# A change to a kernel

A Trainium2 kernel in raw Bass. Each change is traced through the code before it is run; then its result is given, and at the end why.

## The inputs

From the reference program:

~~~python
D_MODEL = 1024
BATCH = 1
SEQ = 512
DEPTH = 2
N_BRANCHES = 4
BRANCH_WIDTH = D_MODEL // 4
HEAD_DIM = 64
N_HEADS = BRANCH_WIDTH // HEAD_DIM
HGRN_CHUNK = 64
IDX_HEADS = 8
IDX_DIM = 32
TOPK_MAX = 256
Q_BLOCK = 128
ROPE_THETA = 10000.0
RWKV_W_LORA = 32
RWKV_A_LORA = 32
RWKV_V_LORA = 32
RWKV_G_LORA = 64
RWKV_COLS = 3 * BRANCH_WIDTH + RWKV_W_LORA + RWKV_A_LORA + RWKV_G_LORA
D_FF = 4 * D_MODEL
NORM_EPS = 1e-6
RWKV_GN_EPS = 64e-5
MASK_VALUE = -1e30
COL_SIZES = (
    BRANCH_WIDTH, BRANCH_WIDTH, BRANCH_WIDTH, BRANCH_WIDTH,
    BRANCH_WIDTH, BRANCH_WIDTH, BRANCH_WIDTH,
    IDX_HEADS * IDX_DIM, IDX_DIM, IDX_HEADS,
    RWKV_COLS,
    BRANCH_WIDTH, BRANCH_WIDTH, BRANCH_WIDTH, N_HEADS,
    N_BRANCHES * D_MODEL,
)
IN_COLS = sum(COL_SIZES)
kernel_name = 'hybrid_gated_hgrn2_dsa_rwkv7_fox'
F32 = jnp.float32
_drawn_inputs = setup_inputs
def setup_inputs(seed: int = 0) -> dict:
    key = jax.random.key(seed)
    ks = jax.random.split(key, 32)
    W = BRANCH_WIDTH
    def nrm(k, shape, scale):
        return scale * jax.random.normal(k, shape, F32)
    def gain(k, n):
        return 1.0 + nrm(k, (DEPTH, n), 0.02)
    return {
        'x': nrm(ks[0], (BATCH, SEQ, D_MODEL), 1.0),
        'norm_mix_pre': gain(ks[1], D_MODEL),
        'norm_mix_post': gain(ks[2], D_MODEL),
        'norm_mlp_pre': gain(ks[3], D_MODEL),
        'norm_mlp_post': gain(ks[4], D_MODEL),
        'w_in': nrm(ks[5], (DEPTH, D_MODEL, IN_COLS), D_MODEL ** -0.5),
        'w_branch': nrm(ks[6], (DEPTH, N_BRANCHES, W, D_MODEL), W ** -0.5),
        'w_out': nrm(ks[7], (DEPTH, D_MODEL, D_MODEL), D_MODEL ** -0.5),
        'hgrn_lb_logits': nrm(ks[8], (DEPTH, W), 1.0),
        'hgrn_norm_w': gain(ks[9], HEAD_DIM),
        'fox_f_bias': 2.0 + nrm(ks[10], (DEPTH, N_HEADS), 0.5),
        'rwkv_mu': jax.random.uniform(ks[11], (DEPTH, RWKV_COLS), F32),
        'rwkv_w0': -3.0 + nrm(ks[12], (DEPTH, W), 1.0),
        'rwkv_w2': nrm(ks[13], (DEPTH, RWKV_W_LORA, W), 0.5 * RWKV_W_LORA ** -0.5),
        'rwkv_a0': nrm(ks[14], (DEPTH, W), 0.5),
        'rwkv_a2': nrm(ks[15], (DEPTH, RWKV_A_LORA, W), RWKV_A_LORA ** -0.5),
        'rwkv_g2': nrm(ks[16], (DEPTH, RWKV_G_LORA, W), RWKV_G_LORA ** -0.5),
        'rwkv_k_k': 0.85 + nrm(ks[17], (DEPTH, W), 0.05),
        'rwkv_k_a': 1.0 + nrm(ks[18], (DEPTH, W), 0.05),
        'rwkv_r_k': nrm(ks[19], (DEPTH, N_HEADS, HEAD_DIM), 0.1),
        'rwkv_ln_w': gain(ks[20], W),
        'rwkv_ln_b': nrm(ks[21], (DEPTH, W), 0.02),
        'rwkv_v0': nrm(ks[22], (DEPTH - 1, W), 0.5),
        'rwkv_v1': nrm(ks[23], (DEPTH - 1, W, RWKV_V_LORA), W ** -0.5),
        'rwkv_v2': nrm(ks[24], (DEPTH - 1, RWKV_V_LORA, W), RWKV_V_LORA ** -0.5),
        'w_up': nrm(ks[25], (DEPTH, D_MODEL, D_FF), D_MODEL ** -0.5),
        'w_down': nrm(ks[26], (DEPTH, D_FF, D_MODEL), D_FF ** -0.5),
    }
def setup_inputs(seed=0):
    import zlib
    import numpy as np
    out = dict(_drawn_inputs(seed))
    spreads = {}
    factors = {'norm_mlp_pre': 2.72,
     'norm_mlp_post': 2.907,
     'hgrn_norm_w': 13.517,
     'rwkv_ln_w': 19.107,
     'rwkv_ln_b': 18.539,
     'norm_mix_post': 2.749,
     'fox_f_bias': 5.521,
     'rwkv_r_k': 4.058}
    for name, (base, spread) in spreads.items():
        noise = np.random.default_rng([zlib.crc32(name.encode()), seed]).standard_normal(out[name].shape)
        drawn = base * np.exp(spread * noise) if base else spread * noise
        out[name] = jnp.asarray(drawn.astype(out[name].dtype))
    for name, factor in factors.items():
        out[name] = (out[name] * factor).astype(out[name].dtype)
    return out
~~~

## The kernel

This version passes the check below. Parts that the changes do not touch are left out, as marked.

~~~python
import numpy as np
import concourse.bass as bass
from concourse import mybir
from contextlib import ExitStack
LAYERS, T, D = 2, 512, 1024
P = 128
KT = D // P
W = D // 4
HD = 64
H = W // HD
NT = T // P
FT = W // P
IH, IDIM, TOPK = 8, 32, min(256, T // 4)
# ... lines 14 to 19 left out
SLOTS, AHEAD = 4, 3
# ... lines 21 to 30 left out
UNIT = {name: (kind, "dve" if name in RAW[:3] else "act") for name, kind, _ in PROJ_A + PROJ_B + PROJ_C + PROJ_D}
UNIT.update({f"gate{n}": ("fm", "act") for n in range(4)}, out=("fm", "act"))
UNIT.update({f"branch{n}": ("br", "dve") for n in range(4)})
ORDER = [(name, 0, n) for name, _, n in PROJ_A + PROJ_B + PROJ_C]
ORDER += [("gate0", 0, 4), ("branch0", 0, 4), ("gate0", 4, 8), ("branch0", 4, 8), ("gate1", 0, 4)]
ORDER += [("branch1", 0, 4), ("gate1", 4, 8), ("branch1", 4, 8), ("dq", 0, 2), ("dk", 0, 2), ("gate2", 0, 3)]
ORDER += [("dv", 0, 2), ("gate2", 3, 4), ("branch2", 0, 4), ("gate2", 4, 8), ("branch2", 4, 8), ("gate3", 0, 4)]
ORDER += [("branch3", 0, 4), ("gate3", 4, 8), ("branch3", 4, 8), ("out", 0, KT)]
DENSE = [(name, i) + UNIT[name] for name, i0, i1 in ORDER for i in range(i0, i1)]
MLP0 = len(DENSE)
BANK0 = -MLP0 % 4
INDEX = {(n, i): k for k, (n, i, _, _) in enumerate(DENSE)}
# ... lines 43 to 45 left out
CHUNK_OF, FIRST_OF = [], []
for k, (name, i, kind, _) in enumerate(DENSE):
    if kind == "br" and i % 4:
        CHUNK_OF.append(CHUNK_OF[-1])
    else:
        CHUNK_OF.append(len(FIRST_OF))
# ... lines 52 to 56 left out
FREED_BY = [max(k for k in range(MLP0) if CHUNK_OF[k] == c) + (DENSE[FIRST_OF[c]][2:] == ("tm", "act") and DENSE[FIRST_OF[c]][1] == 0)
            for c in range(MLP_CHUNK0)] + list(range(MLP0, UNITS))
SKIPPED = (INDEX[("bq", 0)], INDEX[("bk", 0)])
assert (CHUNKS + len(SKIPPED)) % SLOTS == 0 and (MLP_CHUNK0 + len(SKIPPED)) % SLOTS == 0
SLOT = [(c + sum(CHUNK_OF[k] <= c for k in SKIPPED)) % SLOTS for c in range(CHUNKS + AHEAD + 1)]
LOADS = [SLOT[:CHUNKS].count(i) for i in range(SLOTS)]
LOADED = [SLOT[:c + 1].count(SLOT[c]) for c in range(CHUNKS)] + [LOADS[i] + 1 for i in range(AHEAD + 1)]
assert all(SLOT[CHUNK_OF[INDEX[(n, 0)]]] < SLOTS - 1 for n in ("ai", "bv", "dv"))
BEFORE = [max((b for b in range(c) if SLOT[b] == SLOT[c]), default=None) for c in range(CHUNKS)]
END, _n = [], 0
for _, _, kind, _ in DENSE:
    _n += FT if kind == "br" else KT
    END.append(_n)
def schedule():
    reach, taken, gated = {}, {}, {}
    at = 0
    def place(key, steps, limit):
        nonlocal at
        at = max(at, min(at + steps, END[INDEX[limit]]))
        reach[key], taken[key], gated[key] = at, at - TAKE_LAG, at - GATE_LAG
    def all_of(key, last):
        nonlocal at
        end = END[INDEX[last]]
        at = max(at, end)
        reach[key], taken[key], gated[key] = at, max(end, at - TAKE_LAG), max(end, at - GATE_LAG)
    all_of("A0", ("aq", 1))
    all_of("A", ("ag", 1))
    for lv in range(8):
        place(("a_level", lv), FILL["a_level"][lv], ("cl", 0))
    for c in range(NT + 1):
        place(("a_keys", c), FILL["a_keys"], ("cl", 0))
    for c in range(NT):
        place(("a_chunk", c), FILL["a_chunk"], ("cl", 0))
    for i in range(2):
        place(("a_norm", i), FILL["a_norm"], ("cl", 0))
    all_of("B", ("bv", 1))
    for r in range(7):
        place(("b_rope", r), FILL["b_rope"][r], ("branch0", KT - 1))
# ... lines 95 to 101 stand in the diff
        for n in range(2):
            place(("b_att", i, n), FILL["b_att"][n][i % 2], ("gate1", 3))
            taken[("b_att", i, n)] = held
    all_of("C", ("gate1", 3))
    place("c_start", FILL["c_start"], ("gate2", 2))
    for i in range(2):
        place(("c_prep", i), FILL["c_prep"][i], ("gate2", 2))
    for c in range(NT):
        for n in range(2):
            place(("c_mask", c, n), FILL["c_mask"], ("gate2", 2))
        for lv in range(1, 7):
            for n in range(2):
                place(("c_level", c, lv, n), FILL["c_level"][n], ("gate2", 2))
        for i in range(3):
            place(("c_out", c, i), FILL["c_out"][i], ("gate2", 2))
    for i in range(2):
        place(("c_norm", i), FILL["c_norm"], ("dv", 1))
    all_of("D", ("gate2", 3))
    for i in range(2):
        place(("d_prep", i), FILL["d_prep"], ("gate3", 3))
    taken[("d_prep", 1)] = at
    held = at
    for i in range(16):
        for n in range(2):
            place(("d_att", i, n), FILL["d_att"][n], ("gate3", 3))
# ... lines 127 to 131 left out
FILL = {"a_level": (8, 8, 8, 8, 8, 8, 8, 8), "a_keys": 2, "a_chunk": 2, "a_norm": 4, "b_rope": (8, 4, 4, 3, 3, 3, 3), "b_ix": 1, "b_topk": (5, 6),
# ... lines 133 to 144 left out
for name, n in (("ones", P), ("eps", 1), ("ident", P), ("blk", P), ("roth", P), ("roti", P), ("rep", P), ("reprot", P),
# ... lines 146 to 151 left out
def constants():
# ... lines 153 to 155 left out
    put("ident", (i == j) * 1.0)
# ... lines 157 to 190 left out
    def at(self, layer, k):
        return self.handle, layer * self.per_layer + k
    def up(self, times=1):
        self.count += times
        return self.handle, 1
def trunk_kernel(nc, x_in, wproj, wmerge, wrest, par_in, con_in, mask_in, rope_in, out):
# ... lines 197 to 201 left out
    with ctx:
# ... lines 203 to 205 left out
        def signal(name, per_layer):
            signals.append(Signal(ctx.enter_context(nc.semaphore(name)), name, per_layer))
            return signals[-1]
# ... lines 209 to 242 left out
        def C(name, lo=0, hi=P, n=P):
            return con[lo:hi, CC[name]:CC[name] + n]
# ... lines 245 to 248 left out
        def heads(ap):
            return ap.rearrange("p (h t) -> p h t", h=H)
        def over_heads(ap):
            return ap[:, None, :].to_broadcast([P, H, P])
# ... lines 253 to 260 left out
        def level(side, k):
            m = (side * len(LEVELS) + k) * P
            return over_heads(msk[:, m:m + P])
        def half(i):
            return slab[:, i // 2, (i % 2) * T:(i % 2 + 1) * T]
        c_halves = [half(i) for i in (24, 25, 26, 27, 28, 29, 31, 18, 19)]
        c_pairs = [slab[:, 12, :], slab[:, 13, :]]
        lora = par[:, NPAR:NPAR + 256]
        v1w = par[:, NPAR + 256:NPAR + 320].rearrange("p (t n) -> p t n", t=FT)
        v2w = par[0:32, NPAR + 320:NPAR + 576]
        once = ctx.enter_context(nc.semaphore("tables_loaded"))
        ones_loaded = ctx.enter_context(nc.semaphore("ones_loaded"))
        par_first = ctx.enter_context(nc.semaphore("params_first_loaded"))
        masks_loaded = ctx.enter_context(nc.semaphore("masks_loaded"))
        x_loaded = [ctx.enter_context(nc.semaphore(f"x_loaded_{i}")) for i in range(4)]
        masks_ready = ctx.enter_context(nc.semaphore("masks_ready"))
        cleared = ctx.enter_context(nc.semaphore("buffers_cleared"))
        carrier = ctx.enter_context(nc.semaphore("wait_carrier"))
        stored = ctx.enter_context(nc.semaphore("out_stored"))
        rope_in_ = signal("rope_loaded", 16)
        w_arrived = [ctx.enter_context(nc.semaphore(f"weights_arrived_{s}")) for s in range(SLOTS)]
        par_loaded = signal("params_loaded", 32)
        x_tiles = signal("x_updated", 2 * KT)
        dense_done = signal("dense_done", UNITS)
        w_hi_done = signal("weights_hi_ready", CHUNKS)
        w_split = signal("weights_split", CHUNKS)
        act_took = signal("act_took_dense", ACT0)
        dve_took = signal("dve_took_dense", DVE0 + 16 * QUARTERS)
        relu_done = signal("relu_ready", 8 * QUARTERS)
        hid_hi = signal("hidden_hi_ready", 8 * QUARTERS)
        dve_step = signal("dve_step", 175)
        act_step = signal("act_step", 7)
        squared = signal("squared", 4 * KT)
        sumsq = signal("sum_of_squares", 4)
        added = signal("squares_added", 2 * (KT - 2))
        xsummed = signal("x_squares_added", KT - 1)
        v_ready = signal("eps_term_ready", 1)
        rstd_done = signal("rstd_by_exp", 3)
        rstd_tr = signal("rstd_transposed", 1)
        rstd_col = signal("rstd_column_ready", 1)
        h_hi = signal("h_hi_ready", 2 * KT)
        h_ready = signal("h_ready", 2 * KT)
        h_raw = signal("h_normalized_raw", KT)
        h_norm_hi = signal("h_normalized_hi", KT)
        h_norm = signal("h_normalized", KT)
        a_prep = signal("a_gate_logit_ready", 1)
        a_ln = signal("a_log_gate_ready", 1)
        a_sig = signal("a_sigmoids_ready", 4)
        a_diff = signal("a_decay_exponents_ready", 7)
        a_exp = signal("a_decays_ready", 7)
        a_ops = signal("a_level_operands_ready", 8)
        a_kd = signal("a_key_exponents_ready", 1)
        a_kde = signal("a_key_decays_ready", 1)
        a_kops = signal("a_chunk_operands_ready", 1)
        a_sc = signal("a_scores_ready", 8 * NT)
        a_sc_used = signal("a_scores_taken", 8 * NT)
        a_tr = signal("a_keys_transposed", 4)
        a_tr_used = signal("a_keys_taken", 4)
# ... lines 319 to 370 left out
        c_m = signal("c_pairwise_ready", 6 * NT)
        c_mu = signal("c_pairwise_masked", 6 * NT)
        c_x1 = signal("c_inverse_started", NT)
# ... lines 374 to 379 left out
        c_u = signal("c_solution_ready", NT)
# ... lines 381 to 400 left out
        def _(sp):
# ... lines 402 to 418 left out
            with sp.Fori(0, LAYERS) as layer:
                def rows(src, per_layer, at, n=1):
                    return src[bass.ds(sp.snap(layer * per_layer + at), n)]
                for c in range(SLOTS, MLP_CHUNK0):
                    name, i, kind, _ = DENSE[FIRST_OF[c]]
                    sp.wait_ge(*dense_done.at(layer, FREED_BY[BEFORE[c]] + 1))
                    if kind == "br":
# ... lines 426 to 446 left out
        def _(pe):
# ... lines 448 to 450 left out
            with pe.Fori(0, LAYERS) as L:
# ... lines 452 to 460 left out
                def begin(d):
                    name, i, kind, _ = DENSE[d]
                    c = CHUNK_OF[d]
                    if kind == "br":
# ... lines 465 to 467 left out
                    if kind == "tm" or d == 0:
                        c += i == 0
                    if d == FIRST_OF[CHUNK_OF[d]]:
# ... lines 471 to 474 left out
                def dense(place_):
                    for s_ in range(step[0], REACH[place_]):
                        d = sum(e <= s_ for e in END)
                        name, i, kind, _ = DENSE[d]
                        k = s_ - (END[d - 1] if d else 0)
                        c = CHUNK_OF[d]
                        src = u if name in RAW or name == "out" else hn
                        if k == 0:
                            begin(d)
                        if name == "bs":
                            pe.wait_ge(*h_norm.at(L, k + 1))
                        o_ = bank(d)
                        if kind == "tm":
                            tt = 2 * i + k // 4
                            pair = SLOT[c - i]
                            for k_ in (2 * (k % 4), 2 * (k % 4) + 1):
                                ins = product3(o_[:, (tt % 2) * W:(tt % 2 + 1) * W].rearrange("p (a n) -> p a n", a=2),
                                               [h[:, k_, tt * P:(tt + 1) * P] for h in src],
                                               [w[:, pair:pair + 2, k_ * P:(k_ + 1) * P] for w in wsp], k_ == 0, k_ == KT - 1)
                        elif kind == "br":
                            ins = product3(o_[:, :], weights(c, i % 4 * FT + k), [v[:, int(name[-1]) % 2, k, :] for v in y],
                                           k == 0, k == FT - 1)
                        else:
                            ins = product3(o_[:, :], weights(c, k), [v[:, k, :] for v in src], k == 0, k == KT - 1)
                        if s_ + 1 == END[d]:
                            ins.then_inc(*dense_done.up())
                    step[0] = REACH[place_]
                def enter():
                    begin(0)
                    begin(1)
                    for k in range(KT):
# ... lines 506 to 511 left out
                        ins = mm(ps[4][:, :], C("ones"), xsq[:, k, :], start=k == 0, stop=k == KT - 1)
                    ins.then_inc(*sumsq.up())
                    step[0] = END[1]
                def norm_total(j, b, first):
                    pe.wait_ge(*added.at(L, (j + 1) // 2 * (KT - 2)))
                    mm(ps[b][:, :], C("ones"), rstd[:, :], start=first, stop=False)
                    pe.wait_ge(*squared.at(L, (j + 1) * KT))
                    mm(ps[b][:, :], C("ones"), tmp[:, (KT - 1) % 4, :], start=False, stop=True).then_inc(*sumsq.up())
                def attention(which, q, k, v, pt):
                    base = 16 * which
                    def logits(p):
# ... lines 523 to 533 left out
                        if not last:
                            for side in range(2):
                                mm(ps[4 + side][:, b * P:n], C("ident"), C("cneg"), start=False, stop=True).then_inc(*at_lg.up())
                    def transposed(i):
# ... lines 538 to 540 left out
                        for j in range(i // H + 1):
                            ins = pe.transpose(ps[6][:, j * P:(j + 1) * P], S(6 + i % 4 // 2, i % 2)[:, j * P:(j + 1) * P],
                                               C("ident"))
# ... lines 544 to 558 left out
                    for p in range(8):
                        if p + 1 < 8:
                            logits(p + 1)
                        dense(("bd"[which] + "_att", 2 * p, 0))
                        transposed(2 * p)
                        dense(("bd"[which] + "_att", 2 * p, 1))
                        if p:
                            outputs(p - 1)
                        dense(("bd"[which] + "_att", 2 * p + 1, 0))
                        transposed(2 * p + 1)
                        dense(("bd"[which] + "_att", 2 * p + 1, 1))
# ... lines 570 to 582 left out
                dense("A0")
                pe.wait_ge(once, ONCE)
                pe.wait_ge(*rstd_done.at(L, 1))
                for tt in range(NT):
                    ins = pe.transpose(ps[7][:, tt * P:(tt + 1) * P], rstd[:, tt * P:(tt + 1) * P], C("ident"))
                ins.then_inc(*rstd_tr.up())
                dense("A")
                pe.wait_ge(*rstd_col.at(L, 1))
                E, k_ = S(5), S(1)
                for lv in range(8):
                    dense(("a_level", lv))
# ... lines 594 to 611 left out
                dense(("a_keys", 0))
                pe.wait_ge(*a_kops.at(L, 1))
                for c in range(NT):
# ... lines 615 to 618 left out
                    for t in range(FT):
                        ins = pe.transpose(ps[4][:, t * P:(t + 1) * P], S(19)[:, t, c * P:(c + 1) * P], C("ident"))
                    ins.then_inc(*a_tr.up())
                    dense(("a_keys", c + 1))
# ... lines 623 to 625 left out
                pe.wait_ge(*act_took.at(L, TAKEN_BY["act"][INDEX[("ai", 1)]]))
                for c in range(NT):
# ... lines 628 to 645 left out
                    dense(("a_chunk", c))
                dense(("a_norm", 0))
                pe.wait_ge(*a_sq.at(L, 2))
                for t in range(FT):
                    mm(ps[4 + t][:, :], C("blk"), S(19, t), start=True, stop=True).then_inc(*a_ss.up())
                dense(("a_norm", 1))
                dense("B")
                pe.wait_ge(*a_var.at(L, 1))
                pe.wait_ge(*act_took.at(L, TAKEN_BY["act"][INDEX[("bs", 0)]]))
                for tt in range(NT):
                    ins = pe.transpose(ps[7][:, tt * P:(tt + 1) * P], small[:, tt * P:(tt + 1) * P], C("ident"))
                ins.then_inc(*b_iwt.up())
                for r, (src, t, con_name) in enumerate(((8, 0, "roth"), (8, 1, "roth"), (9, 0, "roth"), (9, 1, "roth"),
                                                        (11, 0, "roti"), (11, 1, "roti"))):
                    if r >= 2:
                        pe.wait_ge(*b_rope.at(L, r - 1))
                    mm(ps[4 + r % 2][:, :], C(con_name), S(src, t), start=True, stop=True).then_inc(*b_rot.up())
                    dense(("b_rope", r))
                mm(ps[6][:, :], C("rep", 0, IDIM), small[0:IDIM, :], start=True, stop=True).then_inc(*b_rep.up())
                pe.wait_ge(*b_rope.at(L, 5))
                mm(ps[4][:, :], C("reprot", 0, IDIM), small[0:IDIM, :], start=True, stop=True).then_inc(*b_rot.up())
                dense(("b_rope", 6))
                pe.wait_ge(*b_rope.at(L, 7))
                pe.wait_ge(*b_iwc.at(L, 1))
                n_ix = 0
                for b in range(1, NT):
                    for t in range(2):
                        if n_ix:
                            pe.wait_ge(*b_relu.at(L, n_ix))
                        for j in range(4):
                            lo = j * IDIM
                            mm(ps[4 + j][:, 0:(b + 1) * P], S(11)[lo:lo + IDIM, t, b * P:(b + 1) * P],
                               S(0, 1)[lo:lo + IDIM, 0:(b + 1) * P], start=True, stop=True).then_inc(*b_ix.up())
                        n_ix += 4
                        dense(("b_ix", n_ix - 1))
                pe.wait_ge(*b_relu.at(L, n_ix))
                dense(("b_topk", TOPK // 8 - 1))
# ... lines 683 to 688 stand in the diff
                pe.wait_ge(*c_mix.at(L, 2))
# ... lines 690 to 696 stand in the diff
                pe.wait_ge(*c_vhc.at(L, 1))
                for t in range(FT):
                    mm(ps[6 + t][:, :], v2w[:, t * P:(t + 1) * P], S(11, 0)[0:32, :], start=True, stop=True)\
                        .then_inc(*c_vg.up())
                pe.wait_ge(*c_sg.at(L, 4))
                for t in range(FT):
                    pe.wait_ge(*c_sq.at(L, t + 1))
                    mm(ps[4 + t][:, :], C("blk"), S(5, t), start=True, stop=True).then_inc(*c_ss.up())
                dense(("c_prep", 0))
                for t in range(FT):
                    pe.wait_ge(*c_vgs.at(L, 2))
                    pe.wait_ge(*c_bsq.at(L, 1 + t))
                    mm(ps[6 + t][:, :], C("blk"), S(0, t), start=True, stop=True).then_inc(*c_ss.up())
                dense(("c_prep", 1))
                pe.wait_ge(*c_til.at(L, 1))
                n_tr = 0
                for src in (8, 5, 14):
                    for half in range(2):
                        if n_tr >= 4:
                            pe.wait_ge(*c_tru.at(L, n_tr - 3))
                        for cc in range(2):
                            for t in range(FT):
                                ins = pe.transpose(ps[4 + n_tr % 4][:, cc * 256 + t * P:cc * 256 + (t + 1) * P],
                                                   S(src)[:, t, (2 * half + cc) * P:(2 * half + cc + 1) * P], C("ident"))
# ... lines 721 to 725 left out
                LTm, MTm, RBm, RKm, X_, XT_, R_, *PPs = c_halves
                for c in range(NT):
                    cs = slice(c * P, (c + 1) * P)
                    for i, ops in ((0, ((BB, AA), (KK, AA))), (2, ((BB, RT), (KK, RT))), (4, ((AA, BB),))):
# ... lines 730 to 732 left out
                        if i >= 4:
                            dense(("c_mask", c, 0))
                            pe.wait_ge(*c_mu.at(L, 6 * c + 2))
                        for m, (a_, b_) in enumerate(ops):
                            for t in range(FT):
                                for side in range(2):
# ... lines 739 to 741 left out
                                    if m == len(ops) - 1 and t == FT - 1:
                                        ins.then_inc(*c_m.up())
                    dense(("c_mask", c, 1))
                    pe.wait_ge(*c_mu.at(L, 6 * c + 6))
                    pe.wait_ge(*c_x1.at(L, c + 1))
                    for lv in range(1, 7):
# ... lines 748 to 763 left out
                        level_product(ps[4], LTm, X_, 0).then_inc(*c_pp.up())
                        dense(("c_level", c, lv, 0))
# ... lines 766 to 768 left out
                        if lv < 6:
                            level_product(ps[5], XT_, PP, 0).then_inc(*c_xx.up())
                        level_product(ps[6], PP, XT_, 1).then_inc(*c_xx.up())
                        dense(("c_level", c, lv, 1))
# ... lines 773 to 783 left out
                    dense(("c_out", c, 0))
                    pe.wait_ge(*c_bu.at(L, c + 1))
                    pe.wait_ge(*c_xxu.at(L, 11 * c + 11))
                    for h in range(H):
                        hs = slice(h * HD, (h + 1) * HD)
                        ins = mm(ps[5][:, hs], XT_[:, h * P:(h + 1) * P], R_[:, hs], start=True, stop=True)
                    ins.then_inc(*c_u.up())
                    dense(("c_out", c, 1))
# ... lines 792 to 814 left out
                    dense(("c_out", c, 2))
                pe.wait_ge(*c_yu.at(L, NT))
                pe.wait_ge(*c_st.at(L, NT + 1))
                for t in range(FT):
                    mm(ps[4 + t][:, :], C("blk"), S(3, t), start=True, stop=True).then_inc(*c_mean.up())
                dense(("c_norm", 0))
                for t in range(FT):
# ... lines 822 to 824 left out
                    mm(ps[6 + t][:, :], C("blk"), S(5, t), start=True, stop=True).then_inc(*c_var.up())
                dense(("c_norm", 1))
# ... lines 827 to 830 left out
                dense("D")
                pe.wait_ge(*y_ready.at(L, 2))
                dense(("d_prep", 0))
# ... lines 834 to 837 left out
                dense(("d_prep", 1))
                pe.wait_ge(*d_bcu.at(L, H))
                pe.wait_ge(*act_took.at(L, TAKEN_BY["act"][INDEX[("dv", 1)]]))
                attention(1, S(10), S(11), slab[:, 12, :].rearrange("p (c n) -> p c n", c=NT), 8)
                dense("branches")
                outs = INDEX[("out", 0)]
                begin(outs)
                begin(outs + 1)
                for k in range(KT):
                    pe.wait_ge(*m_split.at(L, k + 1))
                    for d in (outs, outs + 1):
                        ins = product3(bank(d)[:, :], weights(CHUNK_OF[d], k), [v[:, k, :] for v in u], k == 0, k == KT - 1)
# ... lines 850 to 852 left out
                dense("rest")
# ... lines 854 to 877 left out
                def eps_term(j):
                    if j == 10:
                        pe.wait_ge(*xsummed.at(L, KT - 1))
                        mm(ps[4][:, :], C("ones"), xsq[:, 0, :], start=True, stop=True).then_inc(*sumsq.up())
                    if j == 12:
                        pe.wait_ge(*v_ready.at(L, 1))
                        mm(ps[5][:, :], C("ones"), xsq[:, 1, :], start=True, stop=False)
# ... lines 885 to 889 left out
        def _(act):
            fn = act.activation
            def link(ins, sig=act_step):
                ins.then_inc(*sig.up())
                act.wait_ge(*sig.at(L, sig.count))
# ... lines 895 to 908 left out
            with act.Fori(0, LAYERS) as L:
# ... lines 910 to 934 left out
                place = [0]
                def gate_free(n, m):
                    g = n * 2 + m // 4 - 1
                    if g >= 0:
# ... lines 939 to 941 left out
                        else:
                            act.wait_ge(*product.at(L, TAKEN_BY["dve"][INDEX[("branch0", m_)]]))
# ... lines 944 to 946 left out
                def take_steps(steps, split_steps=0):
                    while place[0] < MLP0 and END[place[0]] <= steps:
                        d = place[0]
                        name, i, kind, by = DENSE[d]
                        c = CHUNK_OF[d]
# ... lines 952 to 971 left out
                        place[0] += 1
                        split_to(place[0])
                    while split_at[0] < MLP0 and END[split_at[0]] <= split_steps:
                        split_to(split_at[0] + 1)
                def split_to(last):
                    for d in range(split_at[0], last):
                        c = CHUNK_OF[d]
                        if c and (d == FIRST_OF[c] if DENSE[d][2] == "br" else d + 1 == MLP0 or CHUNK_OF[d + 1] > c):
                            hi_part(c + AHEAD)
                    split_at[0] = max(split_at[0], last)
# ... lines 982 to 1020 left out
                def attn_out(which, b):
                    act.wait_ge(*at_pv.at(L, which * NT + b + 1))
                    if b == 0 and which:
                        act.wait_ge(*dense_done.at(L, INDEX[("branch1", KT - 1)] + 1))
                    fn(y[0][:, 1, :, b * P:(b + 1) * P], ps[7][:, b % 2 * 256:b % 2 * 256 + 256].rearrange("p (t n) -> p t n", t=FT),
                       ACT.Copy).then_inc(*y_hi.up())
                hi_part(AHEAD)
# ... lines 1028 to 1032 left out
                norm_rstd(1, bias=C("eps", n=1))
                act.wait_ge(*lb_in.at(L, 1))
                fn(col[:, 7, 0:4], col[:, 6, 0:4], ACT.Exp).then_inc(*lb_exp.up())
                take_steps(END[INDEX[("aq", 0)]])
# ... lines 1037 to 1042 left out
                for m in range(4):
                    norm_hi(m)
                    if m == 1:
                        split_to(INDEX[("ag", 0)] + 1)
                take_steps(END[INDEX[("ag", 0)]])
                for m in range(4, KT):
                    norm_hi(m)
                take_steps(END[INDEX[("ag", 1)]])
# ... lines 1051 to 1103 left out
                take(("b_topk", TOPK // 8 - 1))
# ... lines 1105 to 1108 left out
                    t = i_ % FT
                    fn(S(2 + i_ // FT, t), ps[b][:, :], ACT.Sigmoid, bias=pcol("w0" if i_ < FT else "a0", t)).then_inc(*c_sg.up())
                for i_ in range(3):
                    lora_taken(i_, 4 + i_)
                lora_taken(3, 4)
                act.wait_ge(*c_vh.at(L, 1))
                fn(S(11, 0)[0:32, :], ps[5][0:32, :], ACT.Copy).then_inc(*c_vhc.up())
                for t in range(FT):
                    fn(S(5, t), S(13, t), ACT.Square, scale=pcol("kk", t)).then_inc(*c_sq.up())
                for t in range(FT):
                    act.wait_ge(*c_vg.at(L, t + 1))
                    fn(S(6, t), ps[6 + t][:, :], ACT.Sigmoid, bias=pcol("v0", t)).then_inc(*c_vgs.up())
                take("C")
                for t in range(FT):
                    fn(S(4, t), S(13, t), ACT.Copy, scale=pcol("kk", t))
                act.wait_ge(*c_sg.at(L, 4))
                for t in range(FT):
                    ins = fn(S(0, t), S(3, t), ACT.Identity, scale=pcol("ka", t), bias=col[:, 5, 6 + t:7 + t])
                ins.then_inc(*c_kf.up())
                act.preload_act_table(ACT.Ln)
                act.wait_ge(*c_ex.at(L, 1))
                fade = float(np.exp(-0.5))
                fn(slab[:, 6, :], slab[:, 1, :], ACT.Exp, scale=-fade)
# ... lines 1132 to 1138 stand in the diff
                fn(v1st[:, :, :].rearrange("p t n -> p (t n)"), slab[:, 14, :], ACT.Copy)
                take("c_start")
                take(("c_prep", 0))
                take(("c_prep", 1))
                tmf = [slab[:, i, :] for i in (1, 2, 4)]
                for n_tr in range(6):
                    act.wait_ge(*c_tr.at(L, n_tr + 1))
                    fn(tmf[n_tr // 2][:, (n_tr % 2) * T:(n_tr % 2 + 1) * T], ps[4 + n_tr % 4][:, :], ACT.Copy)\
                        .then_inc(*c_tru.up())
                X_, XT_, R_ = c_halves[4:7]
                for c in range(NT):
                    take(("c_mask", c, 1))
                    for k_ in range(11):
                        act.wait_ge(*c_xx.at(L, 11 * c + k_ + 1))
                        n = LEVELS[k_ // 2 + 1]
                        tgt, bk, side = (X_, 5, 0) if k_ % 2 == 0 and k_ < 10 else (XT_, 6, 1)
                        if k_ == 10:
                            ins = fn(halves(tgt, n, side), packed(ps[bk][:, 0:256], n), ACT.Copy)
                        else:
                            for r in range(2):
                                rs = slice(r * HD, (r + 1) * HD)
                                into = tgt[rs, :].rearrange("p (h r b two n) -> p h r b two n", r=2, two=2, h=H, n=n)[:, :, r, :, side, :]
                                from_ = ps[bk][rs, 0:256].rearrange("p (h r b n) -> p h r b n", r=2, h=H, n=n)[:, :, r, :, :]
# ... lines 1162 to 1170 left out
                    act.wait_ge(*c_u.at(L, c + 1))
# ... lines 1172 to 1191 left out
                fn(s5, s5, ACT.Ln, bias=C("ones", SM_F, SM_F + H, 1)).then_inc(*d_ln.up())
# ... lines 1193 to 1199 left out
                norm_rstd(2, bias=C("eps", n=1))
# ... lines 1201 to 1208 left out
                def split_ahead(q, j, times):
                    c = MLP_CHUNK0 + (j + AHEAD) % 16
                    s_ = (j + AHEAD) % SLOTS
                    assert SLOT[c] == s_
                    act.wait_ge(w_arrived[s_], L * (16 * LOADS[s_]) + q * 64 + 16 * (LOADED[c] + 4 * ((j + AHEAD) // 16)))
# ... lines 1214 to 1235 left out
        def _(pool):
            pool.memset(v1st[:, :, :], 0.0).then_inc(cleared, 1)
            for c in (1, 2):
                pool.wait_ge(w_hi_done.handle, c + 1)
                if c == 2:
                    pool.wait_ge(w_split.handle, 2)
                pool.tensor_tensor(wlo[:, c, :], wraw[:, c, :], whi[:, c, :].bitcast(f32), SUB).then_inc(w_split.handle, 1)
            with pool.Fori(0, LAYERS) as L:
                def lo_part(c):
                    pool.wait_ge(*w_hi_done.at(L, c + 1))
                    s_ = SLOT[c]
                    for n in range(4):
                        cs = slice(n * W, (n + 1) * W)
                        ins = pool.tensor_tensor(wlo[:, s_, cs], wraw[:, s_, cs], whi[:, s_, cs].bitcast(f32), SUB)
                    ins.then_inc(*w_split.up())
                def add_square(j, m):
                    first = j // 2 * (KT - 2)
                    pool.wait_ge(*squared.at(L, j * KT + m + 1))
                    if m > 1:
                        pool.wait_ge(*added.at(L, first + m - 1))
                    pool.tensor_tensor(rstd[:, :], rstd[:, :], tmp[:, m % 4, :], ADD).then_inc(*added.up())
                first_out = CHUNK_OF[INDEX[("out", 0)]]
                for c in range(AHEAD, MLP_CHUNK0 + AHEAD):
                    if 0 < c - AHEAD - first_out < KT - 1:
                        add_square(1, c - AHEAD - first_out)
# ... lines 1261 to 1267 stand in the diff
                pool.sem_inc(carrier, 1)
                pool.memset(acc[:, :, :], 0.0).then_inc(*acc0.up())
                def lo_ahead(q, j, times):
                    s_ = (j + AHEAD) % SLOTS
                    pool.wait_ge(*w_hi_done.at(L, q * 16 + (MLP_CHUNK0 + j + AHEAD + 1)))
                    for n in range(4):
                        cs = slice(n * W, (n + 1) * W)
                        ins = pool.tensor_tensor(wlo[:, s_, cs], wraw[:, s_, cs], whi[:, s_, cs].bitcast(f32), SUB)
                    ins.then_inc(*w_split.up(times))
                with pool.Fori(0, QUARTERS - 1) as q:
                    for j in range(16):
                        lo_ahead(q, j, QUARTERS - 1)
                for j in range(16):
                    lo_ahead(QUARTERS - 1, j, 1)
                    if j < KT - 1:
                        if j:
                            pool.wait_ge(*xsummed.at(L, j))
                        pool.tensor_tensor(xsq[:, 0, :], xsq[:, 0, :], xsq[:, j + 1, :], ADD).then_inc(*xsummed.up())
                    if j >= 10:
                        add_square(3, j - 9)
        @block.vector
        def _(dve):
            tt, ts, stt = dve.tensor_tensor, dve.tensor_scalar, dve.scalar_tensor_tensor
            def link(ins, sig=dve_step):
                ins.then_inc(*sig.up())
                dve.wait_ge(*sig.at(L, sig.count))
# ... lines 1294 to 1310 left out
            with dve.Fori(0, LAYERS) as L:
                def carry_wait():
                    dve.sem_inc(carrier, 1)
# ... lines 1314 to 1320 left out
                def residual_enter(j, src, gain, part, split_gain, first):
                    dve.wait_ge(*rstd_done.at(L, j))
                    base = dve_step.count
                    def add(m):
                        dve.wait_ge(*dve_step.at(L, base + m + 1))
# ... lines 1326 to 1330 left out
                    for m in range(KT + 2):
                        if m < KT:
                            stt(src[:, m, :], src[:, m, :], pcol(gain, m), rstd[:, :], MUL, MUL).then_inc(*dve_step.up())
# ... lines 1334 to 1340 left out
                place = [0]
                def gated(place_):
                    gated_to(GATED_TO[place_])
                def gated_to(steps):
                    while place[0] < MLP0 and END[place[0]] <= steps:
                        d = place[0]
                        name, m, kind, _ = DENSE[d]
                        if kind == "br":
                            n, g_ = int(name[-1]), tmp[:, m % 4, :]
                            dve.wait_ge(*dense_done.at(L, d + 1))
                            dve.wait_ge(*act_took.at(L, TAKEN_BY["act"][INDEX[(f"gate{n}", m)]]))
# ... lines 1352 to 1354 left out
                        place[0] += 1
# ... lines 1356 to 1360 left out
                def taken_raw(name, i):
                    d = INDEX[(name, i)]
# ... lines 1363 to 1394 left out
                for m in range(KT):
# ... lines 1396 to 1398 left out
                    if m == 3:
                        taken_raw("ag", 0)
                        dve.wait_ge(*a_ln.at(L, 1))
                        for t in range(FT):
                            carry_wait()
# ... lines 1404 to 1425 left out
                for lv in range(8):
                    for c in range(NT):
                        dve.wait_ge(*a_sc.at(L, lv * NT + c + 1))
                        if lv == 0:
                            tt(heads(AT[c]), heads(ps[4 + c][:, :]), over_heads(C("ident")), MUL).then_inc(*a_sc_used.up())
                        else:
                            carry_wait()
                            n_ = LEVELS[lv - 1]
                            dve.copy_predicated(halves(AT[c], n_, 1).rearrange("p (h b) n -> p h b n", h=H),
# ... lines 1435 to 1462 left out
                dve.wait_ge(*act_took.at(L, TAKEN_BY["act"][INDEX[("bv", 1)]]))
# ... lines 1464 to 1482 left out
                for b in range(1, NT):
# ... lines 1484 to 1495 left out
                    link(tt(sc[:, b * P:n], sc[:, b * P:n], C("cneg"), ADD))
                for r in range(TOPK // 8):
                    for b in range(1, NT):
                        n = (b + 1) * P
                        sc = scores(b)
                        carry_wait()
                        ins = dve.max(col[:, b, :], sc)
                    link(ins)
                    gated_to(GATED_TO[("b_topk", r)] - 2)
                    carry_wait()
# ... lines 1506 to 1510 left out
                    gated(("b_topk", r))
# ... lines 1512 to 1524 left out
                def softmax(which, bias, between=()):
# ... lines 1526 to 1537 left out
                    def masked(i):
# ... lines 1539 to 1544 left out
                        carry_wait()
# ... lines 1546 to 1563 left out
                dve.wait_ge(*act_took.at(L, TAKEN_BY["act"][INDEX[("cl", 0)]]))
                softmax(0, lambda b, h, n: C("cneg") if b == 0 else scores(b), ((3, 15, 1), (2, 14, 2), (1, 13, 2), (0, 12, 2)))
                dve.wait_ge(*c_sg.at(L, 2))
                for t in range(FT):
                    carry_wait()
# ... lines 1569 to 1582 left out
                link(tt(slab[:, 7, :], v1st[:, :, :].rearrange("p t n -> p (t n)"), slab[:, 14, :], SUB))
                link(stt(slab[:, 7, :], slab[:, 6, :], pcol("flag"), slab[:, 7, :], MUL, MUL))
                link(tt(slab[:, 14, :], slab[:, 14, :], slab[:, 7, :], ADD), c_ex)
                dve.wait_ge(*c_ss.at(L, 2))
                for t in range(FT):
                    ins = ts(S(5, t), ps[4 + t][:, :], 1e-24, None, ALU.max)
                ins.then_inc(*c_kkv.up())
                dve.wait_ge(*c_kf.at(L, 1))
                link(tt(slab[:, 13, :], slab[:, 13, :], slab[:, 0, :], MUL))
                for t in range(FT):
                    stt(S(0, t), S(12, t), pcol("rk", t), S(13, t), MUL, MUL).then_inc(*c_bsq.up())
                gated(("c_prep", 0))
                dve.wait_ge(*c_exd.at(L, 1))
                tt(slab[:, 6, :], slab[:, 6, :], slab[:, 12, :], MUL)
                dve.wait_ge(*c_kkr.at(L, 1))
                link(tt(slab[:, 4, :], slab[:, 4, :], slab[:, 5, :], MUL))
                link(tt(slab[:, 3, :], slab[:, 3, :], slab[:, 4, :], MUL))
                stt(slab[:, 7, :], slab[:, 7, :], -1.0, slab[:, 4, :], MUL, MUL)
                link(tt(slab[:, 5, :], slab[:, 8, :], slab[:, 3, :], MUL))
                dve.wait_ge(*c_ss.at(L, 4))
                for t in range(FT):
                    tt(S(0, t), ps[6 + t][:, :], S(14, t), MUL)
                link(tt(slab[:, 8, :], slab[:, 8, :], slab[:, 13, :], MUL), c_til)
                link(dve.memset(st[:, :, :], 0.0), c_st)
# ... lines 1607 to 1620 stand in the diff
                            pair = c_pairs[i // 2].rearrange("p (m t two n) -> p m t two n", m=2, two=2, n=P)
                            mask = C("slt" if i < 2 else "sle")[:, None, None, :].to_broadcast([P, 2, FT, P])
                            ins = tt(pair[:, :, :, i % 2, :], ps[4 + i][:, :].rearrange("p (m t n) -> p m t n", m=2, n=P),
                                     mask, MUL)
                        else:
                            carry_wait()
                            m0 = len(LEVELS) * P
# ... lines 1628 to 1636 stand in the diff
                        n = LEVELS[lv]
                        dve.copy_predicated(halves(PPs[lv % 2], n, 0).rearrange("p (h b) n -> p h b n", h=H),
                                            level_half(1, lv, n, 0), packed(ps[4][:, 0:256], n)
                                            .rearrange("p (h b) n -> p h b n", h=H)).then_inc(*c_ppu.up())
# ... lines 1641 to 1646 stand in the diff
                    link(ins)
                    for t in range(FT):
                        ins = ts(st[:, t, :], st[:, t, :], col[:, 3, t * NT + c:t * NT + c + 1], None, MUL)
                    link(ins, c_st)
                    gated(("c_out", c, 2))
                dve.wait_ge(*c_mean.at(L, 2))
                for t in range(FT):
                    ins = stt(S(3, t), ps[4 + t][:, :], -1.0 / HD, S(3, t), MUL, ADD)
                link(ins, c_cen)
                dve.wait_ge(*c_var.at(L, 2))
                for t in range(FT):
                    ins = ts(S(5, t), ps[6 + t][:, :], 1.0 / HD, GN_EPS, MUL, ADD)
                ins.then_inc(*c_vv.up())
                dve.wait_ge(*c_rr.at(L, 1))
                link(tt(slab[:, 3, :], slab[:, 3, :], slab[:, 5, :], MUL))
                for t in range(FT):
                    ins = ts(S(3, t), S(3, t), pcol("lnw", t), pcol("lnb", t), MUL, ADD)
                link(ins)
                link(tt(slab[:, 3, :], slab[:, 3, :], slab[:, 0, :], ADD))
                dve.wait_ge(*c_g.at(L, 2))
                for t in range(FT):
                    ins = tt(S(3, t), ps[4 + t][:, :], S(3, t), MUL)
                link(ins)
                gated("D")
                dve.wait_ge(*dense_done.at(L, INDEX[("branch0", KT - 1)] + 1))
# ... lines 1672 to 1676 left out
                gated_to(END[INDEX[("branch2", 1)]])
                dve.wait_ge(*d_ln.at(L, 1))
                link(tt(t5, t5, f_, SUB))
                carry_wait()
                dve.tensor_tensor_scan(c5, C("ones", SM_F, SM_F + H, P)[:, 0:1].to_broadcast([H, T]), t5, 0.0, MUL, ADD)\
# ... lines 1682 to 1691 left out
                carry_wait()
# ... lines 1693 to 1770 left out
def kernel(**inputs):
# ... lines 1772 to 1780 left out
    args = [nc.dram_tensor(k, v.shape, mybir.dt.from_np(v.dtype), kind="ExternalInput").ap() for k, v in arrays.items()]
    args.append(nc.dram_tensor("out", (P, KT * T), mybir.dt.float32, kind="ExternalOutput").ap())
# ... lines 1783 to 1786 left out
~~~

## The check

Each version is built for the chip and then run in the instruction-level simulator with its race detector on. The run must end, and the outputs must be finite and agree with the reference within bounds. A version can fail by a data race, a semaphore race, a deadlock, NaN or inf, wrong values, a read of memory that it has not written, or a refusal by the build. The simulator fills memory that was never written with NaN and refuses most reads of bytes that still belong to an earlier tile.

## Change 1, to the kernel above

~~~diff
--- before.py
+++ after.py
@@ -95,7 +95,7 @@
     for i in range(3 * IH):
         place(("b_ix", i), FILL["b_ix"], ("branch0", KT - 1))
     for r in range(TOPK // 8):
-        place(("b_topk", r), FILL["b_topk"][r // 8] + 4 * (r == TOPK // 8 - 1), ("gate1", 3))
+        place(("b_topk", r), FILL["b_topk"][r // 8] + 2 * (r == TOPK // 8 - 1), ("gate1", 3))
     taken[("b_topk", TOPK // 8 - 1)] = at
     held = at
     for i in range(16):
@@ -683,6 +683,7 @@
                 attention(0, S(8), S(9), slab[:, 10, :].rearrange("p (c n) -> p c n", c=NT), 0)
                 pe.wait_ge(*at_pt.at(L, 16))
                 lora_out(2, 6)
+                dense("C")
                 pe.wait_ge(*c_sg.at(L, 1))
                 lora_out(3, 4)
                 pe.wait_ge(*c_sg.at(L, 2))
@@ -690,7 +691,6 @@
                 for t in range(FT):
                     ins = mm(ps[5][0:32, :], v1w[:, t, :], S(14, t), start=t == 0, stop=t == 1)
                 ins.then_inc(*c_vh.up())
-                dense("C")
                 dense("c_start")
                 pe.wait_ge(*at_o.at(L, NT))
                 pe.wait_ge(*c_sg.at(L, 3))
@@ -1132,7 +1132,7 @@
                 fn(slab[:, 8, :], slab[:, 1, :], ACT.Exp, scale=fade)
                 fn(slab[:, 7, :], slab[:, 2, :], ACT.Exp, scale=-fade)
                 fn(col[:, 3, :], col[:, 4, :], ACT.Exp, scale=-fade).then_inc(*c_exd.up())
-                split_to(INDEX[("branch1", 3)] + 1)
+                split_to(INDEX[("gate1", 4)] + 1)
                 act.wait_ge(*c_kkv.at(L, 1))
                 link(fn(slab[:, 5, :], slab[:, 5, :], ACT.Ln))
                 fn(slab[:, 5, :], slab[:, 5, :], ACT.Exp, scale=-0.5).then_inc(*c_kkr.up())
@@ -1261,7 +1261,7 @@
                     lo_part(c)
                     for d in range(MLP0):
                         name, m, kind, _ = DENSE[d]
-                        if kind == "br" and name != "branch0" and CHUNK_OF[d] == c - AHEAD:
+                        if kind == "br" and name != "branch0" and CHUNK_OF[d] == c - AHEAD - ((name, m // 4) == ("branch1", 0)):
                             pool.wait_ge(*product.at(L, TAKEN_BY["dve"][d]))
                             pool.tensor_tensor(acc[:, m, :], acc[:, m, :], tmp[:, m % 4, :], ADD).then_inc(*merged.up())
                 pool.wait_ge(*m_split.at(L, KT))
@@ -1607,14 +1607,13 @@
                 gated(("c_prep", 1))
                 LTm, MTm, RBm, RKm, X_, XT_, R_, *PPs = c_halves
                 dve.wait_ge(*c_tru.at(L, 6))
+                dve.tensor_copy(heads(X_), over_heads(C("ident")))
+                dve.tensor_copy(heads(XT_), over_heads(C("ident")))
                 link(dve.tensor_copy(heads(PPs[1]), over_heads(C("ident"))))
                 for c in range(NT):
                     def by_parity(ap, par):
                         return ap.rearrange("p (t two n) -> p t two n", two=2, n=P)[:, :, par, :]
                     gated(("c_mask", c, 0))
-                    dve.wait_ge(*c_m.at(L, 6 * c + 1))
-                    dve.tensor_copy(heads(X_), over_heads(C("ident")))
-                    link(dve.tensor_copy(heads(XT_), over_heads(C("ident"))))
                     for i in range(6):
                         dve.wait_ge(*c_m.at(L, 6 * c + i + 1))
                         if i < 4:
@@ -1628,9 +1627,10 @@
                             ins = dve.copy_predicated(by_parity(X_, i % 2), msk[:, m0:m0 + P][:, None, :].to_broadcast([P, FT, P]),
                                                       ps[i][:, 0:256].rearrange("p (t n) -> p t n", n=P))
                         ins.then_inc(*c_mu.up())
-                    dve.wait_ge(*c_mu.at(L, 6 * c + 2))
-                    carry_wait()
-                    dve.copy_predicated(heads(XT_), level(0, 0), heads(LTm)).then_inc(*c_x1.up())
+                        if i == 3:
+                            dve.wait_ge(*c_mu.at(L, 6 * c + 2))
+                            carry_wait()
+                            dve.copy_predicated(heads(XT_), level(0, 0), heads(LTm)).then_inc(*c_x1.up())
                     for lv in range(1, 7):
                         dve.wait_ge(*c_pp.at(L, 6 * c + lv))
                         carry_wait()
@@ -1641,6 +1641,10 @@
                         link(dve.tensor_copy(heads(PPs[(lv + 1) % 2]), over_heads(C("ident"))))
                         gated(("c_level", c, lv, 1))
                     gated(("c_out", c, 1))
+                    if c + 1 < NT:
+                        dve.tensor_copy(heads(X_), over_heads(C("ident")))
+                        dve.wait_ge(*c_u.at(L, c + 1))
+                        dve.tensor_copy(heads(XT_), over_heads(C("ident")))
                     dve.wait_ge(*c_s.at(L, c + 1))
                     for t in range(FT):
                         ins = tt(st[:, t, :], st[:, t, :], ps[7][:, t * HD:(t + 1) * HD], ADD)
~~~

### Trace

1. The diff, hunk by hunk.
- `schedule`: the extra fill of the last `b_topk` round falls from 4 to 2. This moves `reach`, `taken`, `gated` and `held`.
- PE: `dense("C")` moves from after `c_vh` to before the wait on `c_sg` 1. It uses dense banks, weight slots and `dense_done`.
- ACT: `split_to` goes one unit further, to `("gate1", 4)`. It touches whi, `w_arrived` and `w_hi_done`.
- Pool: the four adds of `branch1` 0..3 come one chunk later. They touch acc, tmp, `product` and `merged`.
- DVE: the identity copies to `X_` and `XT_` leave the head of the chunk loop. They go before the loop for c=0, and after `gated(("c_out", c, 1))` for c=1..3.
- DVE: the `XT_` predicated copy with `c_x1` moves inside `for i in range(6)`, at i == 3.

2. Fill. TOPK = min(256, 512 // 4) = 128, so there are 16 rounds: 8*5 + 8*6 = 88 steps plus 4 before, plus 2 now. `b_rope` adds 28 and `b_ix` adds 24. PE, ACT and DVE index the same derived tables, and `place` clamps at the end of `("gate1", 3)`. Could the two lost steps leave a gate unit untaken by ACT while PE needs its bank or the chunk three further on? `taken[("b_topk", 15)] = at` and `taken[("b_att", i, n)] = held` make ACT take only units wholly ended by then. The answer depends on whether `at` crosses a multiple of 8. The PROJ tables, which set that, are left out. This remains a possibility of deadlock, not a shown one.

3. `dense("C")` earlier. It runs to the end of `gate1` 3. `begin` for `gate1` i reuses the bank of the unit four before, `branch0` 4+i, since banks go in a cycle of four. That unit is consumed by DVE products, not by ACT. The lora products use `ps[4]` and up, so there is no bank conflict with the dense banks. The weights of `gate1` 3 need `hi_part` of that chunk, issued when ACT passes `gate1` 0, three chunks before. ACT reaches `take(("b_topk", 15))` before the lora sigmoids, so `gate1` 0 passed there would be enough. Attention's own fill also has limit `("gate1", 3)`, so much or all of this range is already asked for before the moved call. The remaining doubt is that of step 2.

4. ACT split. Let B be the chunk of `branch1` 0..3. `split_to(INDEX[("branch1", 3)] + 1)` ran `hi_part(B + 3)`. The new bound also passes `gate1` 4, chunk B+1, and runs `hi_part(B + 4)`. B+4 shares B's slot, so SP's load waits for `dense_done` of `branch1` 3. ACT now stands there before `c_kkr`. Can PE finish `branch1` 3 without `c_kkr`? `branch1` 0..3 is 4 units of FT=2 steps, 8 steps past "C". PE passes `dense("c_start")`, `dense(("c_prep", 0))` and `dense(("c_prep", 1))` before `c_til`, the first wait that needs `c_kkr` through DVE. The banks of `gate1` 0..3 are released by the end of `take("C")`, which ACT has already done. `c_exd` and `c_kf` are signalled before the split. The sizes of the fills are left out; with three places, 8 steps are plausible.

5. DVE while ACT stands there: it waits `c_kf`, issues `c_bsq`, runs `gated(("c_prep", 0))`, then waits `c_exd` and `c_kkr`. It signals `c_kkv` before `c_kf`. Nothing PE needs in the `c_ss` products comes after `c_kkr`. No cycle appears in the printed lines.

6. Pool. For `branch1` 0..3 the condition becomes c == B + AHEAD + 1 = B+4, so Pool does `lo_part(B + 4)` first and then the four adds. For m = 4..7 the tuple comparison is false and the chunk is B+5, handled at c = B+8. The order of adds is preserved, each runs once, and `merged` counts the same sequence. Does the delay close a cycle? A `branch1` 4 product needs tmp[0] back, hence `lo_part(B + 4)`, hence `hi_part(B + 4)`, which step 4 places before `c_kkr` and makes depend only on `dense_done` of `branch1` 3. That unit's product for DVE is not needed for its matmul. The two edits go together. The c range reaches MLP_CHUNK0 + AHEAD, so B+4 is inside.

7. `X_`/`XT_` for c=0. `half(28)` and `half(29)` are both halves of slab 14. PE reads S(14) in transposes 4 and 5; ACT's copies of those increment `c_tru` to 6, which DVE waits for before the new copies. ACT's read of slab 14 into `v1st` precedes these copies on its strict FIFO queue. DVE's own `S(14, t)` reads lie before the linked `c_til`. `link` on `PPs[1]` follows both copies and waits for a later instruction of the same queue. Closed.

8. `X_` for c=1..3. Last ACT write: k_ = 8, level 5. Last PE read: `level_product(ps[4], LTm, X_, 0)` at lv=6, counted by `c_pp`. DVE waited `c_pp` 6c+6 in the level loop, before the new copy. After it only `XT_` is written, at k_ = 10. Closed by `dve.wait_ge(*c_pp.at(L, 6 * c + lv))`.

9. `XT_` for c=1..3. PE reads it in the product for `R_`, after `c_xxu` 11c+11, and signals `c_u`. The new `wait_ge(*c_u.at(L, c + 1))` stands before the copy, so both PE's reads and ACT's last write are ordered. `c_u` precedes `c_s` on PE, which DVE waited for already, so no new cycle arises. At c=3 the guard skips it, and the next layer starts with the copies before the loop.

10. Same-engine hazard. The Trainium skill's Vector engine page says a DVE read after write needs a semaphore or an intervening op. Between the copies and the predicated writes of the next chunk stand the `st` adds with `link(ins)`, a second link, and masks i=0..3. The copies are finished.

11. `c_x1` at i == 3. It reads LTm, written by masks 0 and 1; `wait_ge(c_mu 6c+2)` is kept and `carry_wait()` is kept. It writes only `XT_`, while i=4,5 write `X_`. PE waits for both `c_mu` 6c+6 and `c_x1` c+1 before the levels. The removed wait on `c_m` 6c+1 is repeated by the i=0 trip.

12. Weighing. No fault is certain. The risk is a deadlock from the shorter fill or the further split, resting on omitted tables. The riskiest new access is the `XT_` reset for the next chunk, closed by the `c_u` wait. The edits fit one another, and the forecast is a pass.

Verdict before the run: it passes the check (chance of passing: 72 in 100).

### Result

The version deadlocked.

~~~text
DeadlockException: Deadlock detected!
simulate(): machine quiescent with 13 timeline(s) still parked — deadlock:
  Core 0: DVE waits for an instruction of its own.
  The program has branches, so an instruction said to be still to come may never run.
  Core 0: DVE is stuck at I-13287 (TensorTensor, kernel.py:1373): dve_step (Sem126) is 172 and must be >= 176. DVE I-13281 (TensorTensor, kernel.py:1372) adds 1 on each pass of its loop, and DVE is stuck in that loop at I-13287; 170 more instructions would add to it.
  Core 0: ACT is stuck at I-8727 (Activation, kernel.py:1035): bound_logits_ready (Sem163) is 1 and must
~~~

## Trying a fix

DVE is stuck on its own counter: `dve_step` is 172 and must be at least 176. `link` increments `dve_step` and waits for `layer * per_layer + k`, with `per_layer` declared as 175. In the second layer the first link therefore waits for 175 + 1 = 176. The change removed `link(dve.tensor_copy(heads(XT_), ...))` from the chunk loop, which ran once for each of NT = 4 chunks, and its new copies carry no link. A layer now adds 175 - 4 = 171, so that link brings 172. ACT's wait on `bound_logits_ready`, whose line is cut, likely follows from DVE standing still. The declared count has to become 171. Restoring four links would only pad the count: the copies are ordered by later links. `c_mu`, `c_x1` and `merged` keep their counts.

~~~diff
--- before.py
+++ after.py
@@ -289,5 +289,5 @@
         relu_done = signal("relu_ready", 8 * QUARTERS)
         hid_hi = signal("hidden_hi_ready", 8 * QUARTERS)
-        dve_step = signal("dve_step", 175)
+        dve_step = signal("dve_step", 171)
         act_step = signal("act_step", 7)
         squared = signal("squared", 4 * KT)
~~~

With 171 declared, the first wait of the second layer is for 172, exactly the value reached, and every later link keeps step. First-layer waits do not use the declared total, and that layer ran to its end, so the moved fills and splits did not deadlock there. A race hidden behind the stop, in the second layer or in the new identity copies, remains possible; the `c_pp`, `c_u` and `c_tru` waits cover the copies. A pass is likely. Chance of passing: 88 in 100.

The patched version passed the check.

The pass confirms the count: with 171 declared, both layers ran to the end and the outputs agreed with the reference, though the patched version was not run on a chip. The patch cures the fault, adds no order and gives up no part of the change. The shorter fill, the further split, the Pool shift and the moved copies passed together; no run tested any of them alone.

## Why change 1 failed

The code decides it: `at` returns `layer * self.per_layer + k`, so the declared per-layer count must equal the increments that a layer really makes. `link` without a second argument counts on `dve_step` in DVE and on `act_step` in ACT. Before the change the constant and the increments agreed. Many of the lines that count on `dve_step` are left out, line 1372 of the message among them, so the printed code alone does not give the total. The message does: I-13281 and 170 more instructions make 171. In layer 0 the offset is 0, so a wrong constant stays hidden until layer 1.

A chip would likely hang too, though this was not run: the Trainium skill's page on debugging hangs names unsatisfiable semaphore waits as a cause of hangs.

The trace in hindsight. No step visited `dve_step = signal("dve_step", 175)`. Step 1 lists identity copies that "leave the head of the chunk loop" without saying that one was wrapped in `link`, which increments a counted semaphore. Step 11 covers the removed wait on `c_m` but not the removed increment and wait of `link`. Steps 7 to 10 settle the ordering of the buffers and leave the bookkeeping uncounted. A count of default links removed and added, set against the unchanged constant, would have shown it.

Step 12 is false where it says that no fault is certain and forecasts a pass: four counted increments went while the printed constant stayed. It put the deadlock risk on the shorter fill and the further split; the message blames neither, and the patched version keeps both.

To carry over. When a change adds or removes a `link` or another `then_inc` inside a layer loop, count its increments per layer and compare them with the constant in `signal(...)`, by which the second layer's waits are offset.
